# A change to a kernel

A Trainium2 kernel in raw Bass. Each change is traced through the code before it is run; then its result is given, and at the end why.

## The inputs

From the reference program:

~~~python
D_MODEL = 1024
BATCH = 1
SEQ = 512
DEPTH = 1
DEC_BATCH = 8
DEC_SEQ = 4
PAST_LEN = 4096
PAGE_SIZE = 128
RWKV_HEADS = 8
RWKV_HEAD_DIM = 64
RWKV_WIDTH = RWKV_HEADS * RWKV_HEAD_DIM
LORA_W = 64
LORA_A = 64
LORA_V = 32
LORA_G = 128
RWKV_SPLITS = (RWKV_WIDTH, 2 * RWKV_WIDTH, 3 * RWKV_WIDTH, 3 * RWKV_WIDTH + LORA_W, 3 * RWKV_WIDTH + LORA_W + LORA_A)
RWKV_COLS = 3 * RWKV_WIDTH + LORA_W + LORA_A + LORA_G
GN_EPS = RWKV_HEAD_DIM * 1e-5
CONV_WIDTH = 31
CONV_CH = 512
CONV_BUF = CONV_WIDTH - 1
N_MEM = 256
MEM_HEADS = 4
MEM_HEAD_DIM = 128
MEM_WIDTH = MEM_HEADS * MEM_HEAD_DIM
N_BRANCH = 3
OFF_GLU = RWKV_COLS
OFF_Q = OFF_GLU + 2 * CONV_CH
OFF_GATE = OFF_Q + MEM_WIDTH
IN_COLS = OFF_GATE + N_BRANCH * D_MODEL
N_EXPERTS = 128
TOP_K = 8
D_EXPERT = 256
D_SHARED = 256
ROUTED_SCALE = 2.5
MOE_BLOCK = 64
LN_EPS = 1e-5
ALPHA = (2 * DEPTH) ** 0.25
BETA = (8 * DEPTH) ** -0.25
kernel_name = 'rwkv7_conformer_memattn_moe_deepnorm_step'
~~~

The reference program's inputs, by name, type and shape:

~~~text
x_prompt: float32 [1, 512, 1024]
x_sample: float32 [8, 4, 1024]
state_wkv: float32 [1, 8, 8, 64, 64]
state_shift: float32 [1, 8, 1024]
state_conv: float32 [1, 8, 30, 512]
cache_mem_k: float32 [1, 8, 256, 4, 128]
cache_mem_v: float32 [1, 8, 256, 4, 128]
mem_prompt: float32 [1, 256, 1024]
w_in: float32 [1, 1024, 6400]
w_in_vmix: float32 [0, 1024, 32]
mu_shift: float32 [1, 1792]
mu_vmix: float32 [0, 32]
w0: float32 [1, 512]
w_up: float32 [1, 64, 512]
a0: float32 [1, 512]
a_up: float32 [1, 64, 512]
v0: float32 [0, 512]
v_up: float32 [0, 32, 512]
g_up: float32 [1, 128, 512]
k_k: float32 [1, 512]
k_a: float32 [1, 512]
r_k: float32 [1, 8, 64]
lnx_g: float32 [1, 512]
lnx_b: float32 [1, 512]
w_o_a: float32 [1, 512, 1024]
conv_w: float32 [1, 31, 512]
conv_b: float32 [1, 512]
cn_g: float32 [1, 512]
cn_b: float32 [1, 512]
w_o_b: float32 [1, 512, 1024]
w_mem_kv: float32 [1, 1024, 1024]
w_o_c: float32 [1, 512, 1024]
w_out: float32 [1, 1024, 1024]
ln1_g: float32 [1, 1024]
ln1_b: float32 [1, 1024]
ln2_g: float32 [1, 1024]
ln2_b: float32 [1, 1024]
w_router: float32 [1, 1024, 128]
b_router: float32 [1, 128]
w_e1: float32 [1, 128, 1024, 256]
w_e3: float32 [1, 128, 1024, 256]
w_e2: float32 [1, 128, 256, 1024]
w_s1: float32 [1, 1024, 256]
w_s3: float32 [1, 1024, 256]
w_s2: float32 [1, 256, 1024]
~~~

## The kernel

This version passes the check below. Parts that the changes do not touch are left out, as marked.

~~~python
from contextlib import ExitStack
import concourse.bass as bass
from concourse import mybir
F32 = mybir.dt.float32
U32 = mybir.dt.uint32
I32 = mybir.dt.int32
ALU = mybir.AluOpType
ACT = mybir.ActivationFunctionType
AX = mybir.AxisListType
ds = bass.ds
P = 128
D = 1024
KD = D // P
SEQ, BS, TS = 512, 8, 4
# ... lines 15 to 20 left out
HD = 64
CH = 64
# ... lines 23 to 32 left out
NE, TOPK, DE = 128, 8, 256
# ... lines 34 to 41 left out
NTT = len(TILES)
# ... lines 43 to 65 left out
OUT_WKV = OUT_LOAD + 1
OUT_ALL = OUT_WKV + NTT
FRONT_ONLY = ("column_tile_done", "column_banks_free", "column_tile_copied", "half_tile_done", "half_tile_copied",
              "half_tile_shifted", "glu_done", "glu_tail_turned", "glu_tail_copied", "lora_product", "lora_copied",
              "outgate_product", "outgate_copied", "norms_spread", "keys_normed", "bonus_sums", "bonus_done",
              "lora_weights", "mem_loaded", "conv_rows_written", "mem_weights_used", "mem_rows_copied",
              "memory_written", "key_cache_turned", "sample_att", "sample_rows_copied", "restart_ready",
              "sample_scores", "mem_turned", "memT_ready", "kT_turned", "kT_ready", "key_cacheT_ready",
              "key_sums_read", "sample_att_copied", "sprob_ready", "sprob_turned", "sprobT_ready", "probsT_ready",
              "scores_done", "probs_ready", "probs_turned", "att_copied", "att_done", "rate_inputs", "key_squares",
              "key_sums", "outgate_inputs", "key_norms", "bonus_terms", "sample_att_turned", "sample_decay",
              "sample_maxima", "sprob_raw", "maxima", "scores_read", "key_roots", "rates_cumulated",
              "rates_before", "att_zeroed")
LATE = ("experts_picked", "queue_places", "z_product", "z_mean", "z_squares", "z_variance", "z_deviation", "h_rows_ready",
        "h_turned", "h_turned_copied", "router_done", "router_copied", "shared_hidden", "shared_silu", "shared_act",
        "one_hot_ready", "slots_found", "slot_indices_ready", "rows_gathered_0", "rows_gathered_1", "rows_scattered_0",
        "rows_scattered_1", "pair_rows_turned", "pair_rows_copied", "pair_products", "pair_silu", "pair_hidden",
        "hidden_turned", "hidden_copied", "pair_output", "output_scaled_vector", "output_scaled_scalar", "rounds_known",
# ... lines 84 to 90 stand in the diff
    def __init__(self, nc, ctx):
        self.nc, self.ctx, self.sems = nc, ctx, {}
        self.arena = self.sb("arena", [P, ARENA])
        self.ident = self.sb("ident", [P, P])
        self.fold = self.sb("fold", [P, HD])
        self.upper = self.sb("upper", [P, 2, P])
        self.lower = self.sb("lower", [P, P])
        self.ones = self.sb("ones", [P, P])
        self.heads = self.sb("heads", [P, P])
        self.vec = self.sb("vec", [P, N_VEC])
        self.taps = self.sb("taps", [P, TAPS * KW])
        self.slot = self.sb("slot", [P, 2 * SLOTS])
        self.half = self.sb("half", [P, 1])
        self.row = self.sb("row", [P, NTT])
        self.valid = self.sb("valid", [P, 1])
        self.eps = self.sb("eps", [P, 2])
        self.rounds = self.sb("rounds", [P, 1], I32)
        self.index = self.sb("index", [P, 4, 2], U32)
# ... lines 109 to 111 left out
    def sem(self, name):
        name = REUSED.get(name, name)
        if name not in self.sems:
            self.sems[name] = self.nc.alloc_semaphore(name=name)
        return self.sems[name]
# ... lines 117 to 131 left out
def stage_load(nc, m, io):
# ... lines 133 to 145 left out
    for i, (c0, n) in enumerate(TILES):
# ... lines 147 to 156 left out
    with nc.Block() as block:
# ... lines 158 to 183 left out
        def _(pool):
            pool.memset(m.ident[:], 1.0)
            pool.drain()
            pool.affine_select(out=m.ident[:], in_=m.ident[:], compare_op=ALU.is_equal, fill=0.0, base=0,
# ... lines 188 to 195 left out
            pool.memset(m.eps[:, 0:1], GN_EPS)
            pool.memset(m.eps[:, 1:2], LN_EPS)
# ... lines 198 to 222 left out
            for j in range(KW):
                for h in range(2):
                    cols = spread[:, h * HD:(h + 1) * HD]
                    pool.affine_select(out=cols, in_=cols, compare_op=ALU.not_equal, fill=1.0, base=-32 * j - 16 * h,
# ... lines 227 to 234 left out
        def _(pe):
            pe.wait_ge(m.sem("identity_ready"), 1)
            for g, (sem, val, n, sources, _) in enumerate(groups):
# ... lines 238 to 240 left out
                for k, src in enumerate(sources):
                    last = pe.transpose(m.ps[g % 8][:, k * n:(k + 1) * n] if src.shape[1] == P else None,
                                        src, m.ident[0:n, 0:n])
                last.then_inc(s_t, 1)
        @block.vector
        def _(dve):
            for g, (_, _, n, sources, out) in enumerate(groups):
# ... lines 248 to 266 left out
O_SY = O_SV[1] - TS * HD // 2
O_SSTATE = O_WBUF + 1024
O_STMP = O_TOP + 2 * WEXP
# ... lines 270 to 320 left out
def front_programs(m, io):
# ... lines 322 to 342 left out
    up, down, before = m.at(O_UP, KW, SEQ), m.at(O_DOWN, KW, SEQ), cum
# ... lines 344 to 351 left out
    SCALE = float(P) ** -0.5
    sem = m.sem
# ... lines 354 to 362 left out
    def sync(sp):
# ... lines 364 to 405 left out
              .then_inc(sem("conv_rows_written"), 16)
# ... lines 407 to 409 left out
        for q in range(N_STEP):
            r = q // 2
            if q == 1:
                sp.wait_ge(sem("mem_rows_copied"), 4)
                for t in range(MT):
                    for x, name in enumerate(("out_mk", "out_mv")):
# ... lines 416 to 421 left out
            if b is not None:
# ... lines 423 to 425 left out
            if b is not None:
# ... lines 427 to 432 left out
    def gpsimd(pool):
# ... lines 434 to 441 left out
        for h in range(2):
            r = slice(h * HD, (h + 1) * HD)
# ... lines 444 to 449 left out
    def tensor(pe):
# ... lines 451 to 460 left out
        for j in range(KW):
            pe.transpose(m.ps[4][0:BUF, j * P:(j + 1) * P], ext[:, j, SEQ:SEQ + BUF], m.ident[:, :])
        for j in range(KW):
            last = pe.transpose(m.ps[5][0:BS * TS, j * P:(j + 1) * P], new_glu[:, j, :], m.ident[:, :])
# ... lines 465 to 467 left out
        for g in range(4):
            for k in range(4):
                c = 4 * (g % 2) + k
                mm = pe.transpose(m.ps[g][:, k * P:(k + 1) * P], memrow[:, g // 2, c * P:(c + 1) * P], m.ident[:, :])
# ... lines 472 to 491 left out
        def turn_keys():
            pe.wait_ge(sem("mem_rows_copied"), 4)
            for h in range(MH):
                for t in range(MT):
                    mm = pe.transpose(m.ps[2 + h // 2][:, (h % 2) * NM + t * P:(h % 2) * NM + (t + 1) * P],
                                      kvrow[:, t, h * P:(h + 1) * P], m.ident[:, :])
            mm.then_inc(sem("kT_turned"), 1)
        def turn_cache(b):
# ... lines 500 to 512 left out
            for h in range(MH):
                for t in range(MT):
                    mm = pe.transpose(m.ps[2 + h // 2][:, (h % 2) * NM + t * P:(h % 2) * NM + (t + 1) * P],
                                      kcache[b % 2][:, t, h * P:(h + 1) * P], m.ident[:, :])
# ... lines 517 to 526 left out
        def turn_sample(b):
            pe.wait_ge(sem("sprob_ready"), b + 1)
            for t in range(MT):
                mm = pe.transpose(sample_half(b)[:, t * P:(t + 1) * P], sprob[:, b % 2, t * P:(t + 1) * P], m.ident[:, :])
# ... lines 531 to 551 left out
        def turn_probs(h):
            pe.wait_ge(sem("probs_ready"), h + 1)
            for t in range(MT):
                for i in range(4):
                    mm = pe.transpose(m.ps[4 + t][:, i * P:(i + 1) * P], probs[:, i, t * P:(t + 1) * P], m.ident[:, :])
# ... lines 557 to 565 left out
        def attend(q):
# ... lines 567 to 569 left out
            if b is not None:
                turn_cache(b)
            b = piece(q, 2, 3, BS)
            if b is not None:
                sample_scores(b)
            b = piece(q, 3, 3, BS)
            if b is not None:
                turn_sample(b)
            b = piece(q, 4, 3, BS)
            if b is not None:
                sample_values(b)
            h = piece(q, 3, 6, MH)
            if h is not None:
                scores(h)
            h = piece(q, 5, 6, MH)
            if h is not None:
                turn_probs(h)
            h = piece(q, 6, 6, MH)
            if h is not None:
                mix_values(h)
        def prepare(q):
            for g, (at, bank) in enumerate(LORA_AT):
                if at == q:
                    j, r = g // 2, slice(64 * (g % 2), 64 * (g % 2) + 64)
# ... lines 594 to 604 left out
                    for h, (a, b) in enumerate(halves):
# ... lines 606 to 608 left out
            if q == KEY_SUMS_AT:
                pe.wait_ge(sem("key_squares"), 1)
                pe.wait_ge(sem("key_cacheT_ready"), 10)
                for h, (a, b) in enumerate(halves):
# ... lines 613 to 616 left out
            for j, (at, bank) in enumerate(OUTGATE_AT):
                if at == q:
                    if j == 0:
                        pe.wait_ge(sem("outgate_inputs"), 1)
# ... lines 621 to 625 left out
                    for h, (a, b) in enumerate(halves):
# ... lines 627 to 629 left out
            for j, (at, bank) in enumerate(SPREAD_AT):
                if at == q:
# ... lines 632 to 640 left out
                    for h, (a, b) in enumerate(halves):
# ... lines 642 to 644 left out
            for j, (at, bank) in enumerate(BONUS_AT):
                if at == q:
# ... lines 647 to 651 left out
                    for h, (a, b) in enumerate(halves):
# ... lines 653 to 660 left out
        for b in range(BS):
            mm = pe.transpose(m.ps[6 + b // 4][:, (b % 4) * P:(b % 4 + 1) * P], srows[:, b, :], m.ident[:, :])
# ... lines 663 to 667 left out
        for q, src in enumerate((rec, None, key, val, kkey, bkey)):
            if q in (2, 4):
                pe.wait_ge(s_bc, 2 + q // 2)
            for j in range(KW):
                mm = pe.transpose(m.ps[q][0:NS, j * P:(j + 1) * P],
                                  decay_s[:, j, :] if src is None else src[:, j, SEQ:NT], m.ident[:, :])
            mm.then_inc(sem("sample_rows"), 1)
    def scalar(act):
# ... lines 676 to 685 left out
        copy_tiles(0, T_GLU, KW, ACT.Copy)
        copy_tiles(KW, T_GLU + KW, KW, ACT.Sigmoid)
        copy_tiles(N_GLU, T_Q, N_Q, ACT.Copy)
        act.wait_ge(s_gt, 1)
        act.activation(last_rows[0:BUF, 0, :], m.ps[4][0:BUF, :], ACT.Copy)
        act.activation(last_rows[0:BS * TS, 1, :], m.ps[5][0:BS * TS, :], ACT.Copy).then_inc(s_gc, 1)
        for g in range(4):
            act.wait_ge(sem("mem_turned"), g + 1)
            act.activation(memT[:, 4 * (g % 2):4 * (g % 2) + 4, (g // 2) * P:(g // 2 + 1) * P],
                           m.ps[g][:, :].rearrange("p (k n) -> p k n", k=4), ACT.Copy).then_inc(sem("memT_ready"), 1)
        for half in range(2):
            act.wait_ge(sem("mem_weights_used"), 2 * half + 2)
            for t in range(MT):
                act.activation(kvrow[:, t, half * W:(half + 1) * W], m.ps[4 + 2 * half + t][:, :], ACT.Copy)\
                   .then_inc(sem("mem_rows_copied"), 1)
        def copy_half(q):
# ... lines 702 to 706 left out
            act.activation(tmp[r % 2][:, 1 + a:1 + b], m.ps[h][:, 0:HALF], ACT.Copy)
            act.activation(proj[:, t, 1 + a:1 + b], m.ps[h][:, 0:HALF], ACT.Copy, scale=one_mu[:, t - T_RW:t - T_RW + 1])\
               .then_inc(s_hev, 1)
        def attend(q):
            if q == 0:
                act.wait_ge(sem("kT_turned"), 1)
                for g in range(2):
                    act.activation(kT[:, 2 * g:2 * g + 2, :], m.ps[2 + g][:, :].rearrange("p (k n) -> p k n", k=2), ACT.Copy)\
                       .then_inc(sem("kT_ready"), 1)
            b = piece(q, 1, 3, BS)
            if b is not None:
                act.wait_ge(sem("key_cache_turned"), b + 1)
                for g in range(2):
                    act.activation(kcT[b % 2][:, 2 * g:2 * g + 2, :], m.ps[2 + g][:, :].rearrange("p (k n) -> p k n", k=2),
                                   ACT.Copy).then_inc(sem("key_cacheT_ready"), 1)
            b = piece(q, 2, 3, BS)
            if b is not None:
                act.wait_ge(sem("sample_maxima"), b + 1)
                act.activation(sprob[:, b % 2, :], sample_half(b), ACT.Exp, bias=sstat[:, 0, b:b + 1], scale=SCALE,
                               accum_out=sstat[:, 2, b:b + 1]).then_inc(sem("sprob_raw"), 1)
            b = piece(q, 3, 3, BS)
            if b is not None:
                act.wait_ge(sem("sprob_turned"), b + 1)
                act.activation(sprobT[:, b % 2].rearrange("p t n -> p (t n)"), sample_half(b), ACT.Copy)\
                   .then_inc(sem("sprobT_ready"), 1)
            b = piece(q, 4, 3, BS)
            if b is not None:
                act.wait_ge(sem("sample_att"), b + 1)
                act.activation(srows[:, b, :], sample_half(b)[:, 0:P], ACT.Copy).then_inc(sem("sample_att_copied"), 1)
            h = piece(q, 3, 6, MH)
            if h is not None:
                act.wait_ge(sem("maxima"), h + 1)
                for i in range(4):
                    last = act.activation(probs[:, i, :], m.ps[4 + i // 2][:, (i % 2) * NM:(i % 2 + 1) * NM], ACT.Exp,
                                          bias=stats[:, i:i + 1], scale=SCALE, accum_out=stats[:, 8 + i:9 + i])
                last.then_inc(sem("scores_read"), 1)
            h = piece(q, 5, 6, MH)
            if h is not None:
                act.wait_ge(sem("probs_turned"), h + 1)
                for t in range(MT):
                    act.activation(probsT[:, t, :], m.ps[4 + t][:, :], ACT.Copy).then_inc(sem("probsT_ready"), 1)
            h = piece(q, 6, 6, MH)
            if h is not None:
                act.wait_ge(sem("att_done"), h + 1)
                if h == 0:
                    act.wait_ge(sem("conv_rows_written"), 16 * (1 + BS))
                act.activation(att[:, h, 0:SEQ], m.ps[6][:, :], ACT.Copy).then_inc(sem("att_copied"), 1)
        def prepare(q):
# ... lines 755 to 758 left out
                act.activation(proj[:, T_G, 1:PW], proj[:, T_G, 1:PW], ACT.Sigmoid).then_inc(sem("outgate_inputs"), 1)
            for g, (at, bank) in enumerate(LORA_AT):
                if at == q:
                    j, out, vec = g // 2, (rate, agate)[g % 2], (V_W0, V_A0)[g % 2]
                    act.wait_ge(s_lora, g + 1)
                    for h, (a, b) in enumerate(halves):
                        last = act.activation(out[:, j, a:b], m.ps[bank + h][:, 0:HALF], ACT.Sigmoid,
                                              bias=m.vec[:, vec + j:vec + j + 1])
                    last.then_inc(s_lc, 1)
            for j, (at, bank) in enumerate(OUTGATE_AT):
                if at == q:
                    act.wait_ge(s_g, j + 1)
                    for h, (a, b) in enumerate(halves):
                        last = act.activation(outg[:, j, a:b], m.ps[bank + h][:, 0:HALF], ACT.Copy)
                    last.then_inc(s_gcop, 1)
            if q == KEY_SUMS_AT + 2:
                act.wait_ge(sem("key_sums_read"), 1)
                act.activation(norm, norm, ACT.Sqrt).then_inc(sem("key_roots"), 1)
            if q == N_STEP - 3:
                act.wait_ge(sem("sample_scores"), BS)
                act.wait_ge(sem("att_copied"), MH)
                for h in range(MH):
                    act.activation(q_in[:, h, 0:SEQ], att[:, h, 0:SEQ], ACT.Copy)
# ... lines 782 to 798 left out
        for g in range(2):
            act.wait_ge(sem("sample_att_turned"), g + 1)
            at = SEQ + 4 * SB * g
            for h in range(MH):
                act.activation(sample_cols(q_in[:, h, at:at + 4 * SB]),
                               m.ps[6 + g][:, :].rearrange("p (b c) -> p b c", b=4)[:, :, (h + 1) * WIN - TS:(h + 1) * WIN],
                               ACT.Copy)
        for q in range(6):
            act.wait_ge(sem("sample_rows"), q + 1)
            act.activation(rows[0:NS, q, :], m.ps[q][0:NS, :], ACT.Copy).then_inc(sem("sample_rows_copied"), 1)
    def vector(dve):
# ... lines 810 to 831 left out
        for j in range(KW):
            cols = sample_cols(conv[:, j, SEQ:NT])
            dve.tensor_scalar(cols, cols, m.vec[:, V_CB + j:V_CB + j + 1], None, ALU.add)
# ... lines 835 to 850 left out
        def maxima(q):
            h = piece(q, 3, 6, MH)
            if h is not None:
# ... lines 854 to 862 left out
            if b is not None:
# ... lines 864 to 869 left out
        def normalise(q):
            h = piece(q, 3, 6, MH)
            if h is not None:
# ... lines 873 to 879 left out
            if b is not None:
# ... lines 881 to 885 left out
        def spread_product(j, bank):
            dve.wait_ge(s_back, j + 1)
            for h, (a, b) in enumerate(halves):
# ... lines 889 to 892 left out
        def bonus(j):
            dve.wait_ge(s_bonus, j + 1)
            for h, (a, b) in enumerate(halves):
                last = dve.tensor_tensor(agate[:, j, a:b], m.ps[BONUS_AT[j][1] + h][:, 0:HALF], val[:, j, a:b], ALU.mult)
            last.then_inc(s_bc, 1)
        def prepare(q):
            j = piece(q, 6, 2, KW)
            if j is not None:
# ... lines 901 to 906 left out
            if q == KEY_SUMS_AT:
                dve.wait_ge(sem("key_sums"), 1)
                for h, (a, b) in enumerate(halves):
# ... lines 910 to 915 left out
            if j is not None:
# ... lines 917 to 929 left out
            for j, (at, bank) in enumerate(SPREAD_AT):
# ... lines 931 to 943 left out
            if j is not None:
# ... lines 945 to 947 left out
            if j is not None:
# ... lines 949 to 970 left out
def wkv_programs(m, io):
# ... lines 972 to 975 left out
    up, down, before = m.at(O_UP, KW, SEQ), m.at(O_DOWN, KW, SEQ), m.at(O_BEFORE, KW, NT)
# ... lines 977 to 991 left out
    LEVELS = 6
    heads = [slice(h * HD, (h + 1) * HD) for h in range(2)]
    sem = m.sem
# ... lines 995 to 1014 left out
    sy, st, stmp = m.at(O_SY, TS, R32), m.at(O_SSTATE, R32, HD), m.at(O_STMP, 8, HD)
    def sync(sp):
        sp.wait_ge(sem("sample_vectors_out"), 96)
        vectors = io["sample_vectors"].rearrange("h (b s) q i -> (h b) (s q i)", s=SB)
        for v in range(2):
# ... lines 1020 to 1022 left out
            for h in range(8):
                sp.dma_start(st[64 * v + 8 * h:64 * v + 8 * h + 8].rearrange("p a b -> p (a b)"),
                             io["state_wkv"][0, :, h, v * R32:(v + 1) * R32, :].rearrange("b v k -> b (v k)"))\
                  .then_inc(sem("sample_in"), 16)
    def gpsimd(pool):
# ... lines 1028 to 1036 left out
        def sample_step(t):
# ... lines 1038 to 1040 left out
            for g in range(4):
                rows = slice(8 * g, 8 * g + 8)
                s = st[:, rows, :]
# ... lines 1044 to 1079 left out
        for v in range(2):
            for h in range(8):
                pool.dma_start(io["out_wkv_s"][0, :, h, v * R32:(v + 1) * R32, :].rearrange("b v k -> b (v k)"),
                               st[64 * v + 8 * h:64 * v + 8 * h + 8].rearrange("p a b -> p (a b)"))\
                    .then_inc(sem("sample_states_out"), 16)
        pool.wait_ge(sem("sample_states_out"), 16 * 16)
    def tensor(pe):
# ... lines 1087 to 1090 left out
        def chunk(n, u):
# ... lines 1092 to 1101 left out
            for lv in range(LEVELS):
                for p in range(KW):
# ... lines 1104 to 1114 left out
                    cols = 128 if lv < LEVELS - 2 else 64
                    last = product(out[:, 0:cols], g[:, 2, :], g[:, 0:2].rearrange("p q t -> p (q t)")[:, 0:cols],
# ... lines 1117 to 1140 left out
        for p in range(KW):
            last = pe.transpose(m.ps[KW][0:HD, p * P:(p + 1) * P], state[:, p, :], m.ident[:, :])
        last.then_inc(sem("state_turned"), 1)
    def scalar(act):
        def values(n, u):
            act.activation(vvec[u], val[:, :, ds(n * CH, CH)], ACT.Copy).then_inc(s_v, 1)
        def chunk(n, u, more):
            if more:
                values(n + 1, 1 - u)
            for lv in range(LEVELS - 1):
                for p in range(KW):
                    act.wait_ge(s_sq, 24 * n + KW * lv + p + 1)
                    first = 1 if lv < LEVELS - 2 else 2
                    act.activation(grown[(lv + 1) % 2][:, p, first:3].rearrange("p q t -> p (q t)"),
                                   level_bank(p, lv)[:, first * HD:3 * HD], ACT.Copy).then_inc(s_na, 1)
            for p in range(KW):
                act.wait_ge(s_u, 4 * n + p + 1)
                act.activation(rhs[:, p, :], a(p)[:, 0:64], ACT.Copy, scale=-1.0).then_inc(s_un, 1)
            for p in range(KW):
                act.wait_ge(s_sa, 4 * n + p + 1)
                act.activation(sa[:, p, :], a(p)[:, 64:128], ACT.Copy).then_inc(s_sac, 1)
            for p in range(KW):
                act.wait_ge(s_y, 4 * n + p + 1)
                act.activation(yout[:, p, ds(n * CH, CH)], b(p)[:, 0:64], ACT.Copy).then_inc(s_yc, 1)
# ... lines 1165 to 1168 left out
        act.activation(sout[0:HD].rearrange("p a b -> p (a b)"), m.ps[KW][0:HD, :], ACT.Copy).then_inc(sem("state_rows"), 1)
# ... lines 1170 to 1172 left out
    def vector(dve):
        def vectors(n, u, x):
            cols = ds(n * CH, CH)
            if x == 0:
                dve.tensor_tensor(qri[u][:, :, 0, :], kkey[:, :, cols], before[:, :, cols], ALU.mult)
            elif x == 1:
                dve.tensor_tensor(bvec[u], bkey[:, :, cols], up[:, :, cols], ALU.mult)
            elif x == 2:
                dve.tensor_tensor(qri[u][:, :, 1, :], rec[:, :, cols], down[:, :, cols], ALU.mult)
            else:
                dve.tensor_tensor(kvec[u], key[:, :, cols], up[:, :, cols], ALU.mult).then_inc(s_bd, 1)
# ... lines 1184 to 1227 left out
def load_w13(sp, m, io, e, buf, sem):
    w = m.at(O_WEXP[buf], 3, 2 * D)
    for x, name in enumerate(("w_e1", "w_e3")):
# ... lines 1231 to 1239 left out
def merge_programs(m, io):
# ... lines 1241 to 1254 left out
    sem = m.sem
# ... lines 1256 to 1258 left out
    I = KD // 2
    halves = [slice(h * HALF, (h + 1) * HALF) for h in range(2)]
    prompt = [slice(h * SEQ // 2, (h + 1) * SEQ // 2) for h in range(2)]
    def sample_bank():
        return m.ps[0][:, 0:KW * NS].rearrange("p (j n) -> p j n", j=KW)
    def sync(sp):
# ... lines 1265 to 1271 left out
        for x in range(3):
# ... lines 1273 to 1279 left out
            if x == 2:
                for y, name in enumerate(("w_s1", "w_s3")):
# ... lines 1282 to 1289 left out
    def tensor(pe):
# ... lines 1291 to 1342 left out
        for j in range(KW):
            mm = pe.transpose(m.ps[0][:, j * 32:(j + 1) * 32], syrow[0:32, j * P:(j + 1) * P], m.ident[0:32, 0:32])
# ... lines 1345 to 1365 left out
    def scalar(act):
# ... lines 1367 to 1373 left out
        for i in range(I):
# ... lines 1375 to 1379 left out
            for h in range(2):
                if i == 0:
                    last = act.activation(cdev[:, halves[h]], m.ps[h][:, 0:HALF], ACT.Copy, scale=-1.0 / W)
                elif i == 1:
                    for j in range(KW):
                        last = act.activation(means[:, j, prompt[h]], m.ps[2 * j + h][:, 0:SEQ // 2], ACT.Copy, scale=-1.0 / HD)
                elif i == 2:
                    last = act.activation(cdev[:, halves[h]], m.ps[h][:, 0:HALF], ACT.Sqrt, scale=1.0 / W, bias=m.eps[:, 1:2])
                else:
                    for j in range(KW):
                        last = act.activation(ysq[:, j, prompt[h]], m.ps[2 * j + h][:, 0:SEQ // 2], ACT.Sqrt, scale=1.0 / HD,
                                              bias=m.eps[:, 0:1])
# ... lines 1392 to 1395 left out
        for j in range(KW):
            last = act.activation(conv[:, j, :], conv[:, j, :], ACT.Silu, scale=m.vec[:, V_CG + j:V_CG + j + 1],
                                  bias=m.vec[:, V_CBB + j:V_CBB + j + 1])
        last.then_inc(sem("conv_ready"), 1)
        for i in range(I):
            for u in range(2):
                step(1, i, u)
                if (i, u) == (2, 0):
                    act.wait_ge(sem("sample_sums"), 1)
                    act.activation(sdev, sample_bank(), ACT.Copy, scale=-1.0 / HD).then_inc(sem("sample_means"), 1)
                if (i, u) == (3, 0):
                    act.wait_ge(sem("sample_sums"), 2)
                    act.activation(sdev, sample_bank(), ACT.Sqrt, scale=1.0 / HD, bias=m.eps[:, 0:1])\
# ... lines 1409 to 1412 left out
    def vector(dve):
# ... lines 1414 to 1430 left out
        def finish(j, cols):
            dve.tensor_scalar(yv[:, j, cols], yv[:, j, cols], m.vec[:, V_LG + j:V_LG + j + 1], m.vec[:, V_LB + j:V_LB + j + 1],
                              ALU.mult, ALU.add)
            dve.drain()
            dve.tensor_tensor(yv[:, j, cols], yv[:, j, cols], bonus[:, j, cols], ALU.add)
            dve.drain()
            dve.tensor_tensor(yv[:, j, cols], yv[:, j, cols], outg[:, j, cols], ALU.mult)
# ... lines 1438 to 1461 left out
        for i in range(I):
            for u in range(2):
# ... lines 1464 to 1469 left out
                else:
                    finish(i, slice(0, SEQ))
# ... lines 1472 to 1482 left out
                if (i, u) == (3, 0):
# ... lines 1484 to 1488 left out
                    for j in range(KW):
                        finish(j, slice(SEQ, NT))
# ... lines 1491 to 1502 left out
O_BR = O_WR + D
O_MSTAT = O_BR + NE
O_SCORE = O_MSTAT + 64
O_WEXP = (O_TOP, O_TOP + WEXP, 0, WEXP)
AHEAD = 2
NEP = NE + 2 * AHEAD
O_PLACE = O_SCORE + NTT * NE
O_HT = O_MERGED + KD * NT
O_INFO = O_HT + KD * NT
O_LN = O_INFO + NTT * NEP * 3
assert O_PLACE + NTT * NEP <= O_MERGED and O_LN + 2 * D <= O_TOP
# ... lines 1514 to 1517 left out
O_REST = O_PLACE + NTT * NEP
O_PICK = O_REST + NTT * NE
assert O_PICK + 3 * NE <= O_MERGED
O_SMALLS = O_LN + 2 * D
assert O_SMALLS + 8 * NTT + 32 <= O_TOP
O_OH = O_TOP + 2 * WEXP
O_GATES = O_OH + 2 * NTT * P
assert O_GATES + 4 <= ARENA
O_XG = 2 * WEXP
O_XTE = O_XG + 2 * D
assert O_XTE + 2 * KD * P <= O_WS[0]
O_YG = O_SSIL + 2 * THIRD
O_HE = O_YG + 2 * D
O_SE = O_HE + DE
O_HTE = O_SE + DE
assert O_HTE + DE <= O_HT
O_RES = O_XTE + 2 * KD * P
O_W2S = O_RES + NTT * D
O_ALPHA = O_W2S + 2 * D
O_FOLD32 = O_ALPHA + P
assert O_FOLD32 + BS * TS <= O_PLACE
# ... lines 1539 to 1545 stand in the diff
O_MID = tuple((O_WEXP[x] + y * PART, O_WEXP[x] + y * PART + D) for x in (2, 3) for y in (0, 1))
O_HIGH = tuple((o, o + D) for o in (O_WEXP[2] + 2 * PART, O_WEXP[3] + 2 * PART, O_XG, O_XTE))
O_SPART = O_W2S
assert O_HT + 2 * PART <= O_INFO
RES_ROWS = [P] * (NTT - 1) + [BS * TS]
LAST = (0, 1, 2, 3, NTT - 1)
ABSENT = 4096.0
MAX_ROUNDS = (BS * TS + SEQ + SLOTS - 1) // SLOTS
NP = NE // 2
EARLY_GROUPS = ((0, 0, 3), (0, 1, 7), (0, 2, 6))
def mix_programs(m, io):
    merged, hT = m.at(O_MERGED, KD, NT), m.at(O_HT, KD, NT)
    wout, xr, z = m.at(O_WOUT, KD, D), m.at(O_XROWS, 2, D), m.at(O_LNZ, 2, D)
    lnp, junk, wr = m.at(O_LN, 2, D), m.at(O_JUNK, D), m.at(O_WR, KD, NE)
    ws = [m.at(o, KD, DE) for o in O_WS]
    sact, ssil = m.at(O_SACT, 2, NT), m.at(O_SSIL, 2, THIRD)
    ssam = m.at(O_SSAM, 2, BS * TS)
    stats, score = m.at(O_MSTAT, NTT, 8), m.at(O_SCORE, NTT, NE)
    place, info, bias = m.at(O_PLACE, NTT, NEP), m.at(O_INFO, NTT, NEP, 3), m.at(O_BR, NE)
    picked, counts, rest = m.at(O_OH, NTT, NE), m.at(O_OH + NTT * NE, NTT, NE), m.at(O_REST, NTT, NE)
# ... lines 1566 to 1573 left out
    sem = m.sem
    s_pick, s_pos = sem("experts_picked"), sem("queue_places")
    s_z, s_mean, s_sq = sem("z_product"), sem("z_mean"), sem("z_squares")
    s_var, s_dev, s_h = sem("z_variance"), sem("z_deviation"), sem("h_rows_ready")
    s_ht0, s_hc0, s_rt, s_rc = sem("h_turned"), sem("h_turned_copied"), sem("router_done"), sem("router_copied")
    s_sh, s_ss, s_sa = sem("shared_hidden"), sem("shared_silu"), sem("shared_act")
    s_oh, s_slot, s_idx = sem("one_hot_ready"), sem("slots_found"), sem("slot_indices_ready")
    s_in = [sem(f"rows_gathered_{v}") for v in range(2)]
    s_out = [sem(f"rows_scattered_{v}") for v in range(2)]
    s_t, s_xt = sem("pair_rows_turned"), sem("pair_rows_copied")
    s_gu, s_sil, s_hid = sem("pair_products"), sem("pair_silu"), sem("pair_hidden")
    s_ht, s_hc, s_y = sem("hidden_turned"), sem("hidden_copied"), sem("pair_output")
    s_yv, s_ya = sem("output_scaled_vector"), sem("output_scaled_scalar")
    s_w13 = [sem(f"expert_w13_{v}") for v in range(2)]
    s_w2 = [sem(f"expert_w2_{v}") for v in range(2)]
    s_rounds = sem("rounds_known")
    res, w2s, spart = m.at(O_RES, NTT, D), m.at(O_W2S, 2, D), m.at(O_SPART, PART)
    alpha, hsam = m.at(O_ALPHA, P), m.at(O_HSAM, KD, BS * TS)
    fold32, fold64 = m.at(O_FOLD32, BS * TS), m.at(O_FOLD64, HD)
    fstats, fjunk = m.at(O_CSTAT, NTT, 8), m.at(O_CJUNK, D)
    s_bp, s_base = sem("base_product"), sem("base_copied")
# ... lines 1595 to 1601 stand in the diff
    def z_bank(i, h):
        n = TILES[i][1]
        at = HD * h if n <= HD else 0
        return m.ps[2 * (i % 2) + h][at:at + n, :]
    def final_bank(i, h):
        return m.ps[2 * (i % 4) + h]
    def rounds(eng):
        eng.wait_ge(s_rounds, 1)
        return eng.value_load(m.rounds[0:1, 0:1], min_val=1, max_val=MAX_ROUNDS)
    def sync(sp):
        sp.wait_ge(sem("x_again_1"), 16)
        for e in (2, 3):
            prefetch_expert(sp, m, io, e)
        for i, (c0, n) in enumerate(TILES):
            if i == NTT - 1:
                sp.wait_ge(s_z, NTT)
                for e in (0, 1):
                    prefetch_expert(sp, m, io, e)
# ... lines 1620 to 1622 left out
        for x, name in enumerate(("ln2_g", "ln2_b")):
            sp.dma_start(lnp[:, x, :], io[name][0:1, :].to_broadcast([P, D])).then_inc(sem("ln2_loaded"), 16)
# ... lines 1625 to 1642 left out
        def ranks(i, place, first, n, s):
            for a in range(2):
                t0 = TILES[i][0] + a * HD
                sp.dma_start(m.arena[:, place[i][a]:place[i][a] + n // 2 * D],
                             routed[t0:t0 + HD, first:first + n, :].rearrange("t (x k) d -> t x (k d)", x=2)).then_inc(s[i], 16)
        def low(i):
            ranks(i, O_LOW, 0, 4, s_low)
        def high(i):
            ranks(i, O_HIGH, 6, 2, s_high)
        sp.wait_ge(s_base, 2 * NTT + 17)
# ... lines 1653 to 1669 left out
        sp.dma_start(spart, io["routed_rows"][SEQ * TOPK:NT * TOPK].rearrange("(b y k) d -> y b (k d)", b=BS, k=2)[4:4 * SB])\
          .then_inc(sem("sample_ranks_loaded"), 16)
        for g, i in enumerate(LAST):
            c0, n = TILES[i]
            sp.wait_ge(s_y_out, g + 1)
            if i < NTT - 1:
                sp.dma_start(io["out_y_p"][0, c0:c0 + n, :], res[:, i, :]).then_inc(sem("outputs_written"), 16)
            else:
                sp.dma_start(io["out_y_s"].rearrange("b t d -> (b t) d"), res[0:BS * TS, i, :])\
                  .then_inc(sem("outputs_written"), 16)
        sp.wait_ge(sem("outputs_written"), 16 * OUT_ALL)
    def gpsimd(pool):
        pool.memset(score[:, NTT - 1, :], 1.0).then_inc(sem("score_zeroed"), 1)
        for x, name in enumerate(("ln1_g", "ln1_b")):
# ... lines 1684 to 1686 left out
        for i, (c0, n) in enumerate(TILES):
# ... lines 1688 to 1726 left out
    def tensor(pe):
# ... lines 1728 to 1739 left out
        def turn_h(i):
# ... lines 1741 to 1744 left out
            for k in range(KD):
                mm = pe.transpose(m.ps[4 + k // 4][:, (k % 4) * n:(k % 4 + 1) * n], z[0:n, i % 2, k * P:(k + 1) * P],
                                  m.ident[0:n, 0:n])
# ... lines 1748 to 1767 left out
            pe.wait_ge(s_sa, i + 3)
            shared_half(0, 1, i * THIRD, O_HT - 4 * THIRD, 7)
            shared_half(1, 1, i * THIRD, O_HT - 4 * THIRD, 7).then_inc(s_sh, 1)
        def base(t, h):
            n, cols = RES_ROWS[t], slice(t * P, (t + 1) * P)
            bank = m.ps[7][0:n, :]
            for j in range(2):
                pe.matmul(bank, sact[:, j, cols] if n == P else ssam[:, j, :], w2s[:, j, h * 512:(h + 1) * 512],
                          start=(j == 0), stop=False)
            for k in range(4):
                mm = pe.matmul(bank[:, k * P:(k + 1) * P], hT[:, 4 * h + k, cols] if n == P else hsam[:, 4 * h + k, :], alpha,
                               start=False, stop=(k == 3))
            mm.then_inc(s_bp, 1)
        def fold(i, place, n, s):
            pe.wait_ge(s[i], 32)
            for h in range(2):
                for k in range(n):
                    for a in range(2):
# ... lines 1786 to 1793 stand in the diff
            for i in range(NTT):
                mm = pe.matmul(p_slot[:, 0:6], onehot[:, v, i].rearrange("p e s -> p (e s)"),
                               info[:, i, ds(2 * n, 2), :].rearrange("p e x -> p (e x)"), start=(i == 0), stop=(i == NTT - 1))
            mm.then_inc(s_slot, 1)
        def turn(v):
            for c in range(KD):
                mm = pe.transpose(p_turn[c // 4][:, (c % 4) * P:(c % 4 + 1) * P], xg[:, v, c::KD], m.ident[:, :])
            mm.then_inc(s_t, 1)
        first, second = range(KD // 2), range(KD // 2, KD)
        pe.wait_ge(sem("w_out_loaded"), 32)
        product(0, range(KD))
        product(1, range(KD))
        turn_h(0)
        pe.wait_ge(sem("router_loaded"), 16)
        for i in range(2, NTT):
            product(i, first)
            route(i - 2)
            product(i, second)
            turn_h(i - 1)
# ... lines 1813 to 1844 left out
        with pe.Fori(0, count) as r:
            with pe.Fori(0, NP // 2) as i:
                for v in range(2):
# ... lines 1848 to 1858 left out
                    for j in range(2):
                        mm = pe.transpose(p_ht[:, j * P:(j + 1) * P], hid[:, j::2], m.ident[:, :])
# ... lines 1861 to 1867 left out
                        for h in range(2):
                            for t in range(2):
                                mm = pe.matmul(p_y[h][t * S:(t + 1) * S, :], hidT[:, j, t * S:(t + 1) * S],
                                               w2[2 * v + t][:, j, h * 512:(h + 1) * 512], start=(j == 0), stop=(j == 1))
                    mm.then_inc(s_y, 1)
                    with pe.If((NP // 2) * r + i < 13):
                        if v == 0:
                            with pe.If(i < 7):
                                with pe.If(i > 3):
                                    shared_late(i)
                        with pe.If(i > 7):
                            pe.wait_ge(s_base, 2 * i + (v + 1))
                            for t in range(NTT):
                                with pe.If(i < 9 + t):
                                    with pe.If(i > 7 + t):
                                        base(t, v)
        pe.wait_ge(s_idx, NP * count + 3)
        pe.wait_ge(s_xt, NP * count + 1)
# ... lines 1886 to 1902 stand in the diff
            n = TILES[i][1]
            act.wait_ge(s_mean, i + 1)
            act.activation(junk[0:n, :], z[0:n, i % 2, :], ACT.Square, bias=stats[0:n, i, 3:4], accum_out=stats[0:n, i, 4:5])\
               .then_inc(s_sq, 1)
        def root(i):
            n = TILES[i][1]
            act.wait_ge(s_var, i + 1)
            act.activation(stats[0:n, i, 6:7], stats[0:n, i, 5:6], ACT.Sqrt).then_inc(s_dev, 1)
        def copy_h(i):
            c0, n = TILES[i]
            act.wait_ge(s_ht0, i + 1)
            for g in range(2):
                last = act.activation(hT[:, 4 * g:4 * g + 4, c0:c0 + n],
                                      m.ps[4 + g][:, 0:4 * n].rearrange("p (k n) -> p k n", k=4), ACT.Copy)
            last.then_inc(s_hc0, 1)
        def scores(i):
            n = TILES[i][1]
            act.wait_ge(s_rt, i + 1)
            act.activation(score[0:n, i, :], m.ps[6 + i % 2][0:n, 0:NE], ACT.Sigmoid).then_inc(s_rc, 1)
        def copy_turned(g, v):
            act.wait_ge(s_t, g + 3)
            for x in range(2):
                last = act.activation(xt[:, v, 4 * x:4 * x + 4, :], p_turn[x][:, :].rearrange("p (c s) -> p c s", c=4), ACT.Copy)
# ... lines 1926 to 1948 left out
        count = rounds(act)
        with act.Fori(0, count) as r:
            with act.Fori(0, NP // 4) as i:
                for u in range(4):
                    n = 4 * i + u
                    act.wait_ge(s_gu, NP * r + n + 1)
                    act.activation(sil, p_gu[:, 0:DE], ACT.Silu).then_inc(s_sil, 1)
                    copy_turned(NP * r + n + 1, 1 - u % 2)
                    act.wait_ge(s_y, NP * r + n + 1)
                    act.wait_ge(s_out[u % 2], (16 * NP // 2) * r + 32 * i + 16 * (u // 2) + 16)
                    act.activation(yg[:, u % 2, 512:D], p_y[1][:, :], ACT.Copy, scale=gates[:, u:u + 1]).then_inc(s_ya, 1)
                    if u == 0:
                        with act.If((NP // 4) * r + i < 4):
                            with act.If(i > 1):
                                act.wait_ge(s_sh, 2 * i + 1)
                                act.activation(ssil[:, 1, :], m.ps[7][:, 0:THIRD], ACT.Silu).then_inc(s_ss, 1)
                    if u == 2:
                        with act.If((NP // 4) * r + i < 3):
# ... lines 1967 to 1976 stand in the diff
        slot5 = m.slot[:, 0:S].rearrange("p (a e s) -> p a e s", a=1, e=1).to_broadcast([P, NTT, 2, S])
        def one_hot(n, v):
            at = place[:, :, ds(2 * n, 2)].rearrange("p a (e o) -> p a e o", o=1).to_broadcast([P, NTT, 2, S])
            dve.tensor_tensor(onehot[:, v], slot5, at, ALU.is_equal).then_inc(s_oh, 1)
        def slots_out(g, w):
            dve.wait_ge(s_slot, g + 1)
            for t in range(2):
                rows = slice(t * S, (t + 1) * S)
                dve.tensor_copy(gates[rows, w:w + 1], p_slot[rows, 3 * t + 2:3 * t + 3])
                last = dve.tensor_scalar(m.index[rows, w, :], p_slot[rows, 3 * t:3 * t + 2], FAR, None, ALU.add)
            last.then_inc(s_idx, 1)
        def shared_product(g, j, cols, bank):
            dve.wait_ge(s_ss, g + 1)
            dve.tensor_tensor(sact[:, j, cols], m.ps[bank][:, THIRD:2 * THIRD], ssil[:, g % 2, :], ALU.mult)\
               .then_inc(s_sa, 5 if g == 2 else 1)
        def third(x):
            return slice(x * THIRD, (x + 1) * THIRD)
        den, scale, rows8 = small[:, 0:NTT], small[:, 8:8 + NTT], small[:, 16:16 + NTT]
        def mean(i):
            n = TILES[i][1]
            x, zi, st = xr[0:n, i % 2, :], z[0:n, i % 2, :], stats[0:n, i, :]
# ... lines 1998 to 2002 left out
            for h in range(2):
                cols = slice(h * 512, (h + 1) * 512)
                dve.scalar_tensor_tensor(out=zi[:, cols], in0=x[:, cols], scalar=ALPHA, in1=z_bank(i, h),
                                         op0=ALU.mult, op1=ALU.add, accum_out=st[:, h:h + 1])
            dve.drain()
            dve.tensor_tensor(st[:, 2:3], st[:, 0:1], st[:, 1:2], ALU.add)
            dve.drain()
            dve.tensor_scalar(st[:, 3:4], st[:, 2:3], -1.0 / D, None, ALU.mult).then_inc(s_mean, 1)
        def norm(i):
            n = TILES[i][1]
            zi, st = z[0:n, i % 2, :], stats[0:n, i, :]
            dve.wait_ge(s_sq, i + 1)
            dve.tensor_scalar(st[:, 5:6], st[:, 4:5], 1.0 / D, LN_EPS, ALU.mult, ALU.add).then_inc(s_var, 1)
            dve.scalar_tensor_tensor(out=zi, in0=zi, scalar=st[:, 3:4], in1=lnp[0:n, 0, :], op0=ALU.add, op1=ALU.mult)
            dve.wait_ge(s_dev, i + 1)
            dve.reciprocal(st[:, 7:8], st[:, 6:7])
            dve.drain()
            dve.scalar_tensor_tensor(out=zi, in0=zi, scalar=st[:, 7:8], in1=lnp[0:n, 1, :], op0=ALU.mult, op1=ALU.add)\
               .then_inc(s_h, 1)
        def pick(i):
            dve.wait_ge(s_rc, i + 1)
            dve.tensor_tensor(sel, score[:, i, :], bias, ALU.add)
# ... lines 2025 to 2038 left out
        def weigh(i):
            dve.scalar_tensor_tensor(out=gated, in0=picked[:, i, :], scalar=1.0, in1=score[:, i, :],
                                     op0=ALU.mult, op1=ALU.mult, accum_out=den[:, i:i + 1])
# ... lines 2042 to 2071 left out
        dve.tensor_tensor(place[:, 0:4, 0:NE], m.ps[4][:, :].rearrange("p (a n) -> p a n", a=4), rest[:, 0:4, :], ALU.add)
        dve.wait_ge(s_pos, 2)
        dve.tensor_tensor(place[:, 4, 0:NE], m.ps[5][:, 0:NE], rest[:, 4, :], ALU.add)
# ... lines 2075 to 2081 left out
        dve.tensor_scalar(place[:, :, NE:NEP], place[:, :, 0:NEP - NE], -float(S), None, ALU.add)
# ... lines 2083 to 2092 left out
        def shared_samples():
# ... lines 2094 to 2098 left out
            last = dve.tensor_reduce(fold64, m.ident[:, :].rearrange("p (n x) -> p n x", x=2), AX.X, ALU.add)
            last.then_inc(s_base, 17)
        dve.tensor_scalar(alpha, m.ident[:, :], ALPHA, None, ALU.mult)
        dve.tensor_reduce(fold32.rearrange("p (b t) -> p b t", b=BS),
                          m.ident[:, :].rearrange("p (t x b) -> p b t x", t=TS, x=4), AX.X, ALU.add)
        count = rounds(dve)
        with dve.Fori(0, count) as r:
            with dve.Fori(0, NP // 4) as i:
                for u in range(4):
# ... lines 2108 to 2118 left out
                    with dve.If((NP // 4) * r + i < (7 if u < 2 else 6)):
                        if u == 0:
                            with dve.If(i < 4):
                                with dve.If(i > 1):
                                    dve.wait_ge(s_ss, 2 * i + 1)
                                    dve.tensor_tensor(m.arena[:, ds(2 * THIRD * i + (O_SACT + NT - 4 * THIRD), THIRD)],
                                                      m.ps[7][:, THIRD:2 * THIRD], ssil[:, 1, :], ALU.mult).then_inc(s_sa, 1)
                                with dve.If(i > 2):
                                    shared_samples()
                        if u == 2:
                            with dve.If(i < 3):
                                with dve.If(i > 1):
                                    dve.wait_ge(s_ss, 6)
                                    dve.tensor_tensor(sact[:, 1, third(1)], m.ps[7][:, THIRD:2 * THIRD], ssil[:, 0, :], ALU.mult)\
                                       .then_inc(s_sa, 1)
                        with dve.If(i > 3):
                            dve.wait_ge(s_bp, 4 * i + (u + 1))
                            dve.tensor_copy(m.arena[:, ds(2 * D * i + (O_RES - 8 * D + 512 * u), 512)], m.ps[7][:, :])\
                               .then_inc(s_base, 1)
            for v in range(2):
                dve.wait_ge(s_out[v], (16 * NP // 2) * r + 16 * NP // 2 + 16)
# ... lines 2140 to 2170 stand in the diff
    wkv_sync, wkv_gpsimd, wkv_tensor, wkv_scalar, wkv_vector = wkv_programs(m, io)
    merge_sync, merge_tensor, merge_scalar, merge_vector = merge_programs(m, io)
    mix_sync, mix_gpsimd, mix_tensor, mix_scalar, mix_vector = mix_programs(m, io)
    s_cleared, s_seen = m.sem("front_semaphores_cleared"), m.sem("clearing_seen")
    s_written, s_merged, s_sig = m.sem("outputs_written"), m.sem("tile_merged"), m.sem("gates_ready")
    with nc.Block() as block:
        @block.sync
        def _(sp):
            front_sync(sp)
            wkv_sync(sp)
            merge_sync(sp)
            sp.wait_ge(s_cleared, 1)
            sp.sem_inc(s_seen, 1)
            mix_sync(sp)
        @block.gpsimd
        def _(pool):
            front_gpsimd(pool)
            wkv_gpsimd(pool)
# ... lines 2189 to 2263 left out
~~~

## The check

Each version is built for the chip and then run in the instruction-level simulator with its race detector on. The run must end, and the outputs must be finite and agree with the reference within bounds. A version can fail by a data race, a semaphore race, a deadlock, NaN or inf, wrong values, a read of memory that it has not written, or a refusal by the build. The simulator fills memory that was never written with NaN and refuses most reads of bytes that still belong to an earlier tile.

## Change 1, to the kernel above

~~~diff
--- before.py
+++ after.py
@@ -84,7 +84,7 @@
         "base_product", "base_copied", "low_ranks_loaded_0", "low_ranks_loaded_1", "low_ranks_loaded_2",
         "low_ranks_loaded_3", "middle_ranks_loaded_0", "middle_ranks_loaded_1", "middle_ranks_loaded_2",
         "middle_ranks_loaded_3", "high_ranks_loaded_0", "high_ranks_loaded_1", "high_ranks_loaded_2",
-        "high_ranks_loaded_3", "ranks_added", "final_mean", "final_squares", "final_variance", "final_deviation",
+        "high_ranks_loaded_3", "ranks_added", "final_sums", "final_mean", "final_squares", "final_variance", "final_deviation",
         "final_rows")
 REUSED = dict(zip(LATE, FRONT_ONLY))
 class Memory:
@@ -1539,7 +1539,7 @@
 O_HSAM = O_SSIL
 O_FOLD64 = O_HSAM + KD * BS * TS
 assert O_FOLD64 + HD <= O_YG
-O_CSTAT, O_CJUNK = O_PLACE, O_INFO
+O_CSTAT, O_CJUNK = O_REST, O_INFO
 PART = 2 * D
 O_LOW = ((O_HT, O_HT + PART), (O_WEXP[0], O_WEXP[0] + PART), (O_WEXP[1], O_WEXP[1] + PART),
          (O_WEXP[0] + 2 * PART, O_WEXP[1] + 2 * PART))
@@ -1595,7 +1595,8 @@
     s_low = [sem(f"low_ranks_loaded_{i}") for i in range(NTT - 1)]
     s_mid = [sem(f"middle_ranks_loaded_{i}") for i in range(NTT - 1)]
     s_high = [sem(f"high_ranks_loaded_{i}") for i in range(NTT - 1)]
-    s_all, s_fmean, s_fsq = sem("ranks_added"), sem("final_mean"), sem("final_squares")
+    s_all, s_fsum, s_fmean, s_fsq = (
+        sem("ranks_added"), sem("final_sums"), sem("final_mean"), sem("final_squares"))
     s_fvar, s_fdev, s_y_out = sem("final_variance"), sem("final_deviation"), sem("final_rows")
     S = SLOTS
     p_slot, p_turn, p_gu, p_ht, p_y = m.ps[0], m.ps[1:3], m.ps[3], m.ps[4], m.ps[5:7]
@@ -1786,8 +1787,12 @@
                         part = m.at(place[i][a], n * D)
                         mm = pe.matmul(final_bank(i, h)[a * HD:(a + 1) * HD, :], fold64,
                                        part[:, k * D + h * 512:k * D + (h + 1) * 512],
-                                       start=(place is O_LOW and k == 0), stop=(place is O_HIGH))
+                                       start=False, stop=(place is O_HIGH))
             return mm
+        def summed(i):
+            n = RES_ROWS[i]
+            for h in range(2):
+                pe.matmul(final_bank(i, h)[0:n, :], m.ident[0:n, 0:n], res[0:n, i, h * 512:(h + 1) * 512], start=True, stop=False)
         def find_slots(g, n, v):
             pe.wait_ge(s_oh, g + 1)
             pe.wait_ge(s_idx, g + 1)
@@ -1886,17 +1891,22 @@
         pe.wait_ge(s_hc, NP * count)
         pe.wait_ge(s_yv, NP * count + 1)
         pe.wait_ge(s_ya, NP * count + 1)
+        pe.wait_ge(s_base, 2 * NTT + 17)
+        for i in range(NTT - 1):
+            summed(i)
         for i in range(NTT - 1):
             fold(i, O_LOW, 2, s_low)
         for i in range(NTT - 1):
             fold(i, O_MID, 1, s_mid)
+        for i in range(NTT - 1):
             fold(i, O_HIGH, 1, s_high).then_inc(s_all, 1)
-        pe.wait_ge(s_fmean, 1)
+        pe.wait_ge(s_fsum, 1)
+        summed(NTT - 1)
         pe.wait_ge(sem("sample_ranks_loaded"), 16)
         for h in range(2):
             for k in range(2):
                 mm = pe.matmul(final_bank(NTT - 1, h)[0:BS * TS, :], fold32,
-                               spart[:, k * D + h * 512:k * D + (h + 1) * 512], start=(k == 0), stop=(k == 1))
+                               spart[:, k * D + h * 512:k * D + (h + 1) * 512], start=False, stop=(k == 1))
         mm.then_inc(s_all, 1)
     def scalar(act):
         def square(i):
@@ -1967,10 +1977,15 @@
                             with act.If(i > 1):
                                 act.wait_ge(s_sh, 6)
                                 act.activation(ssil[:, 0, :], m.ps[7][:, 0:THIRD], ACT.Silu).then_inc(s_ss, 1)
+        act.activation(fstats[:, 0, 7:8], m.eps[:, 1:2], ACT.Sqrt)
         for g, i in enumerate(LAST):
-            n, st = RES_ROWS[i], fstats[0:RES_ROWS[i], i, :]
+            n, st, zi = RES_ROWS[i], fstats[0:RES_ROWS[i], i, :], res[0:RES_ROWS[i], i, :]
+            act.wait_ge(s_all, g + 1)
+            for h in range(2):
+                last = act.activation(zi[:, h * 512:(h + 1) * 512], final_bank(i, h)[0:n, :], ACT.Copy, accum_out=st[:, h:h + 1])
+            last.then_inc(s_fsum, 1)
             act.wait_ge(s_fmean, g + 1)
-            act.activation(fjunk[0:n, :], res[0:n, i, :], ACT.Square, bias=st[:, 3:4], accum_out=st[:, 4:5]).then_inc(s_fsq, 1)
+            act.activation(fjunk[0:n, :], zi, ACT.Square, bias=st[:, 3:4], accum_out=st[:, 4:5]).then_inc(s_fsq, 1)
             act.wait_ge(s_fvar, g + 1)
             act.activation(st[:, 6:7], st[:, 5:6], ACT.Sqrt).then_inc(s_fdev, 1)
     def vector(dve):
@@ -2140,31 +2155,26 @@
                 dve.wait_ge(s_in[v], (16 * NP // 2) * r + 16 * NP // 2 + 16)
             dve.tensor_scalar(place, place, -float(S), None, ALU.add)
             dve.drain()
-        def final_mean(g, i):
-            n, st, zi = RES_ROWS[i], fstats[0:RES_ROWS[i], i, :], res[0:RES_ROWS[i], i, :]
-            dve.wait_ge(s_all, g + 1)
-            for h in range(2):
-                cols = slice(h * 512, (h + 1) * 512)
-                dve.scalar_tensor_tensor(out=zi[:, cols], in0=zi[:, cols], scalar=1.0, in1=final_bank(i, h)[0:n, :],
-                                         op0=ALU.mult, op1=ALU.add, accum_out=st[:, h:h + 1])
-            dve.drain()
+        def final_mean(g):
+            st = fstats[0:RES_ROWS[LAST[g]], LAST[g], :]
+            dve.wait_ge(s_fsum, g + 1)
             dve.tensor_tensor(st[:, 2:3], st[:, 0:1], st[:, 1:2], ALU.add)
             dve.drain()
             dve.tensor_scalar(st[:, 3:4], st[:, 2:3], -1.0 / D, None, ALU.mult).then_inc(s_fmean, 1)
-        def final_norm(g, i):
+        dve.wait_ge(sem("ln2_loaded"), 32)
+        final_mean(0)
+        for g, i in enumerate(LAST):
             n, st, zi = RES_ROWS[i], fstats[0:RES_ROWS[i], i, :], res[0:RES_ROWS[i], i, :]
             dve.wait_ge(s_fsq, g + 1)
             dve.tensor_scalar(st[:, 5:6], st[:, 4:5], 1.0 / D, LN_EPS, ALU.mult, ALU.add).then_inc(s_fvar, 1)
             dve.scalar_tensor_tensor(out=zi, in0=zi, scalar=st[:, 3:4], in1=lnp[0:n, 0, :], op0=ALU.add, op1=ALU.mult)
+            if g < NTT - 1:
+                final_mean(g + 1)
             dve.wait_ge(s_fdev, g + 1)
             dve.reciprocal(st[:, 7:8], st[:, 6:7])
             dve.drain()
             dve.scalar_tensor_tensor(out=zi, in0=zi, scalar=st[:, 7:8], in1=lnp[0:n, 1, :], op0=ALU.mult, op1=ALU.add)\
                .then_inc(s_y_out, 1)
-        dve.wait_ge(sem("ln2_loaded"), 32)
-        for g, i in enumerate(LAST):
-            final_mean(g, i)
-            final_norm(g, i)
     return sync, gpsimd, tensor, scalar, vector
 def stage_front_to_experts(nc, m, io):
     front_sync, front_gpsimd, front_tensor, front_scalar, front_vector = front_programs(m, io)
~~~

### Trace

1. Hunks in order.
 - `LATE` gains "final_sums", which shifts the later pairs in `REUSED`.
 - `O_CSTAT` moves from `O_PLACE` to `O_REST`; `fstats` is NTT*8 floats.
 - `s_fsum` is made.
 - `fold` gets `start=False` throughout, and `summed(i)` opens banks with an identity matmul of `res`.
 - The PE tail gains a wait on `s_base`, four `summed`, a split mid/high loop, a wait on `s_fsum` in place of `s_fmean`, and `summed(NTT - 1)`.
 - ScalarE gains a dummy Sqrt into `fstats[:, 0, 7:8]` and copies banks to `res` with `accum_out`.
 - VectorE loses its bank read and runs `final_mean(g + 1)` inside iteration g.

2. Semaphore names. `REUSED = dict(zip(LATE, FRONT_ONLY))` truncates silently, so the counts matter. `FRONT_ONLY` has 60 names. `LATE` has 33 up to "rounds_known", then "base_product" is 34, "ranks_added" 48, "final_sums" 49 and "final_rows" 54. Position 49 is "key_norms", and "final_rows" lands on "sprob_raw". 54 is within 60, and no two late names share a front name. The clearing code is left out; the only front semaphore newly reused is "sprob_raw", incremented by ScalarE in `attend`, well before `mix_programs` begins on that engine.

3. Space of `fstats`. NTT is 5 (544 columns in tiles of 128, the last 32). `fstats` takes 40 floats at `O_REST`; `rest` there holds 5*128 = 640, and `assert O_PICK + 3 * NE <= O_MERGED` bounds the region. `O_RES`, `O_W2S`, `O_ALPHA` and `O_FOLD32` end at or below `O_PLACE`. The new dummy Sqrt writes with no semaphore wait of its own. Could VectorE still be using `rest`? Its printed reads are in `place[:, 0:4, 0:NE] ... rest[:, 0:4, :]` and `place[:, 4, 0:NE] ... rest[:, 4, :]`, before `count = rounds(dve)`. ScalarE has by then run its loop, waiting on `s_gu`, whose products descend from VectorE's one-hot tensors built from `place`. So the reads precede the write. VectorE's end-of-round `dve.tensor_scalar(place, place, ...)` would have raced with the old address; the new address avoids it.

4. Are all `res` values there when `summed` reads them? VectorE increments `s_base` by 17 in `shared_samples`, then once per copy: i=4 and i=5 give u=0..3, i=6 gives u=0,1, ten in all. The total is 27, and `pe.wait_ge(s_base, 2 * NTT + 17)` waits for 27. Addresses: i=4, u=0 gives O_RES; i=6, u=1 gives O_RES + 4D + 512, the second half of tile 4. All five tiles are covered.

5. Are the banks free at `summed(0..3)`, which now runs before any `s_low` wait? It writes all eight banks with `start=True`.
 - Bank 0 (`p_slot`) is guarded by `s_idx`, incremented on VectorE's last read.
 - Banks 1 and 2 (`p_turn`) are guarded by `s_xt`.
 - Bank 4 (`p_ht`) has the `s_hc` wait.
 - Banks 5 and 6 (`p_y`) have `s_yv` and `s_ya`.
 - Bank 7 was last read by the base copies, closed by 27 on `s_base`.
 - Bank 3 (`p_gu`) has no wait in the tail; its readers are ScalarE's Silu and VectorE's hidden product. The `hid` transpose consumes that product, and `s_hc` reports the copy of that transpose, so the reads lie upstream. The exact `s_hid` wait is among the omitted lines.

6. Accumulation. For tile 0, `summed` writes banks 0 and 1, rows 0:128, with `start=True`; the Trainium skill's PSUM page says this clears the bits of that bank on the written quadrants, then overwrites and sets them. `fold` writes rows 0:64 and 64:128 with `start=False`, hence adds. Per half, low gives k=0,1, mid one and high one: four parts plus base. Tiles 0..3 occupy distinct bank pairs, so interleaving groups clears nothing foreign. The sum equals the old `zi + bank`.

7. Operands of `summed`: `m.ident[0:n, 0:n]` and `res[0:n, ...]` both start at partition 0, are fp32, and 512 columns fill one bank. For tile 4, K=M=32. Could its 32-row tile collide with the following K=128 matmul in the bank? The row groups overlap (rows 0:31 are in both), so these are not two disjoint concurrent row tiles; the PE page gives matmuls completing in program order.

8. Tail order. Splitting mid and high changes only the order of waits on `s_mid[i]` and `s_high[i]`. `O_LOW`, `O_MID` and `O_HIGH` do not overlap one another, so no load needs a fold to free its buffer; the middle of the load sequence is omitted. `s_all` reaches 1..4 for tiles 0..3 and 5 for the sample tile.

9. Removed `s_fmean` wait: it protected banks 0 and 1 while VectorE read them. Now ScalarE reads them, and its second copy carries `last.then_inc(s_fsum, 1)`. ScalarE is strict FIFO, so `pe.wait_ge(s_fsum, 1)` follows both reads before `summed(4)` reopens banks 0 and 1. VectorE no longer reads PSUM here.

10. ScalarE overwrites `res` in place. `summed(i)` read it earlier on PE, and `s_all` comes from a later matmul, so that WAR is ordered. The Square then reads ScalarE's own copy: `act.wait_ge(s_fmean, g + 1)` follows VectorE's wait on `s_fsum`, so the write is complete. The sums in `st[:, 0:2]` are likewise complete before VectorE adds them. A fp32 PSUM source and SBUF destination with `accum_out` is legal for ACTIVATE.

11. Handshake run. g=0: ScalarE gives fsum=1, VectorE fmean=1, ScalarE fsq=1, VectorE fvar=1. VectorE scales zi and enters `final_mean(1)`, waiting for fsum=2. ScalarE meanwhile passes fvar=1, gives fdev=1, waits s_all=2, copies and gives fsum=2. VectorE gives fmean=2, takes fdev=1 and finishes tile 0. At g=3 VectorE needs fsum=5, hence s_all=5, for which PE needs only fsum=1 and the sample load. At g=4 no further mean is asked. There is no cycle.

12. VectorE hazards. The first `scalar_tensor_tensor` reads `st[:, 3:4]` after the `s_fsq` wait, which descends from `s_fmean`. Its zi output is reread only after a `dve.drain()`, also at g=4. `reciprocal` overwrites the dummy Sqrt value in `st[:, 7:8]` after `s_fdev`, a later increment of ScalarE. `fjunk` over `info` is written only after `s_all`, behind PE's last slot lookup.

13. The riskiest new access is `summed` writing eight banks ahead of the loads; `pe.wait_ge(s_base, 2 * NTT + 17)` with the four waits around it closes it, except for unseen `s_hid` text. No fault was found, so the forecast is a pass.

Verdict before the run: it passes the check (chance of passing: 86 in 100).

### Result

The version passed the check. It also gave the right result on a Trainium2 chip.

## Why change 1 passed

A near version failed with a data race:

~~~text
RaceCondition: Single-core race (core 0)
WRITE(arena) without proper synchronization with prior op WRITE(arena) which is DVE instruction #1452, but this WRITE is only synchronized with DVE instructions through #1451.
Prior Instruction I-8978 : DVE TensorScalarPtr wait:S[conv_rows_written]>=R[DVE_tmp_8972] out=[dt.float32@arena_set+23722:[[51976, 128], [1, 660]]] in=[dt.float32@arena_set+23722:[[51976, 128], [1, 660]], -64] op0=AluOpType.add reverse0=False op1=AluOpType.bypass reverse1=False apply_transpose=False is_tensor_scalar_addr=False is_scalar_tensor_tensor=False is_tensor_tensor_scan=False negate_second_output=False 
[cut]
~~~

From that version to this one:

~~~diff
--- before.py
+++ after.py
@@ -1540,5 +1540,5 @@
 O_FOLD64 = O_HSAM + KD * BS * TS
 assert O_FOLD64 + HD <= O_YG
-O_CSTAT, O_CJUNK = O_PLACE, O_INFO
+O_CSTAT, O_CJUNK = O_REST, O_INFO
 PART = 2 * D
 O_LOW = ((O_HT, O_HT + PART), (O_WEXP[0], O_WEXP[0] + PART), (O_WEXP[1], O_WEXP[1] + PART),
@@ -1978,5 +1978,5 @@
                                 act.wait_ge(s_sh, 6)
                                 act.activation(ssil[:, 0, :], m.ps[7][:, 0:THIRD], ACT.Silu).then_inc(s_ss, 1)
-        act.activation(fjunk[:, 0:1], m.eps[:, 1:2], ACT.Sqrt)
+        act.activation(fstats[:, 0, 7:8], m.eps[:, 1:2], ACT.Sqrt)
         for g, i in enumerate(LAST):
             n, st, zi = RES_ROWS[i], fstats[0:RES_ROWS[i], i, :], res[0:RES_ROWS[i], i, :]
~~~

The easiest thing to break was the storage of `fstats`, which ScalarE now writes first. It fills `accum_out=st[:, h:h+1]` after `act.wait_ge(s_all, g + 1)`, a PE signal. No printed wait behind that signal covers VectorE's end-of-round `dve.tensor_scalar(place, place, -float(S), None, ALU.add)`.

`O_CSTAT, O_CJUNK = O_REST, O_INFO` keeps it right. `O_REST = O_PLACE + NTT * NEP` begins just past `place`, and the printed reads of `rest` precede VectorE's loop.

The near version had `O_CSTAT` at `O_PLACE`. Its message names as prior write a DVE add over 660 elements in place. That is NTT*NEP, 5*132, so it is the `place` update. The wait on `conv_rows_written` fits, since `REUSED` maps `rows_gathered_1` to that name. The cut message does not name the later write. It is likely the first `accum_out` into `st`, because the near version's dummy Sqrt wrote `fjunk`, at `O_INFO`.

The kernel before the change also used `O_PLACE`, but there VectorE itself wrote the sums after that update and the `dve.drain()` behind it, and ScalarE's first write waited on `s_fmean`. The rule, unordered writes by two engines to the same bytes, comes from the message. The near version on a chip: not run.

The trace in hindsight. Step 3 decided it: it said the `place` update "would have raced with the old address", which the near version's message confirms, although step 13 ranked `summed` as the riskier access. Step 3's aside "544 columns in tiles of 128, the last 32" is false: the slice `[4:4 * SB]` must give 16 rows for each of the 8 samples to fill the 128 partitions of `spart`, so SB is 5, the columns are 512 + 40 = 552 and the last tile has 40; NTT is still 5, and 32 is only the last entry of `RES_ROWS`. Another count is false: step 13's "the four waits around it"; step 5 lists five, on `s_idx`, `s_xt`, `s_hc`, `s_yv` and `s_ya`, beside `s_base`. The other counts recount correctly: 60 front names, 54 late names, 27 on `s_base`, ten base copies and five values of `s_fsum`. Step 2 rested on the unseen clearing code, step 5 on unseen `s_hid` lines for bank 3, and step 8 on an omitted stretch of loads. The pass settles all three for the checker, and the chip gave the right result.

To carry over. When the first write of a scratch buffer moves to another engine, find the last access to the bytes it overlays and check that the new writer's waits cover that access, not only the producer of its inputs.
